# Two-layer transformer trunk with causal mixers, cross attention and gated FFN

A Trainium2 kernel in Tile, and a series of changes to it. Each change is traced through the code, then its result is given.

The kernel runs two layers, each a causal mixer, a cross attention and a gated feed-forward block, on 256 tokens held as eight [128, 256] residual slices of four tiles. Weights arrive by DMA in `block` (the first one in `raw0`), are split into a high and a low float32r part by ScalarE and VectorE, and TensorE accumulates three products per tile in PSUM; PE follows the written order while the other engines are scheduled by Tile, which also sets every semaphore. `Stats` gathers sums of squares for the RMS norms, `Pipe` delays the attention steps by a few ticks, and `Stick`, `Soft` and `Cross` are the three kinds of head. Tiles of one tag in one pool share that tag's slots, so a pool needs the sum over its tags of slots times tile bytes, each tile padded to 32 B per partition. The Trainium skill's SBUF page gives about 208 KiB per partition for all pools: 224 KiB less 16 KiB of DMA scratch, which is 212,992 B.

## The inputs

The reference program's inputs, by name, type and shape:

~~~text
x: float32 [1, 256, 1024]
mem: float32 [1, 256, 1024]
positions: int32 [1, 256]
norm_mix_g: float32 [2, 1024]
norm_xa_g: float32 [2, 1024]
norm_mem_g: float32 [2, 1024]
norm_ffn_g: float32 [2, 1024]
ab_w_in: float32 [1, 1024, 3072]
ab_w_out: float32 [1, 1024, 1024]
fox_w_in: float32 [1, 1024, 3088]
fox_b_f: float32 [1, 16]
fox_w_out: float32 [1, 1024, 1024]
xa_w_q: float32 [2, 1024, 256]
xa_w_kv: float32 [2, 1024, 512]
xa_w_out: float32 [2, 256, 1024]
ffn_w_up: float32 [2, 1024, 5632]
ffn_conv_w: float32 [2, 3, 5632]
ffn_conv_b: float32 [2, 5632]
ffn_w_down: float32 [2, 2816, 1024]
final_norm_g: float32 [1024]
~~~

## The kernel

This version passes the check below.

~~~python
from contextlib import ExitStack
import numpy as np
import concourse.bass as bass
import concourse.tile as tile
from concourse import mybir
from concourse._compat import with_exitstack
F32 = mybir.dt.float32
F32R = mybir.dt.float32r
BF16 = mybir.dt.bfloat16
I32 = mybir.dt.int32
AF = mybir.ActivationFunctionType
ALU = mybir.AluOpType
AX = mybir.AxisListType
P = 128
T = 256
D = 1024
KD = D // P
DH = 64
DFF = 2816
KF = DFF // P
BLK = 1024
WARM = 9
RAW = 4
LATER = -200
LATE = ((2, 3), (2, 2), (2, 2))
EPS = 1e-6
SCALE = DH ** -0.5
MASKED = -1e30
G_MIX, G_XA, G_MEM, G_FFN, G_FIN = 0, 16, 32, 48, 64
C_CONV = 72
C_BF = C_CONV + 2 * 4 * 2 * KF
C_FREQ = C_BF + 1
N_SMALL = C_FREQ + 1
PAD_SMALL = (2048 - 128 - 32) // 4
K_ID, K_ONE, K_TRI, K_NONE, K_ROT, K_MASK = 0, 128, 256, 384, 512, 640
N_CONST = 640 + 128 + 384
DOWN = ((0, 8), (8, 15), (15, 22))
TWO_PI = 6.283185307179586
MAGIC = 12582912.0
def _pieces():
    rest, out = TWO_PI, []
    for bits in (8, 8, 8, 24):
        e = int(np.floor(np.log2(rest)))
        q = 2.0 ** (e - bits + 1)
        c = float(np.floor(rest / q) * q)
        out.append(c)
        rest -= c
    return out
class Block:
    def __init__(self, hi, lo):
        self.hi = hi
        self.lo = lo
@with_exitstack
def trunk(ctx: ExitStack, tc: tile.TileContext, a: dict, out: bass.AP):
    nc = tc.nc
    pool = lambda name, bufs=1, **kw: ctx.enter_context(tc.tile_pool(name=name, bufs=bufs, **kw))
    cst = pool("cst")
    def shift(n):
        pool(f"shift{len(shifts)}").tile([P, n // 4], F32, name=f"shift{len(shifts)}")
        shifts.append(n)
    shifts = []
    wraw = pool("wraw", 7)
    act = pool("act", 1)
    shift(64)
    qkv = pool("qkv", 1)
    shift(32)
    parts = pool("parts", 1)
    shift(32)
    xin = pool("xin", 1)
    shift(64)
    wsp = pool("wsp", 5)
    tmp = pool("tmp", 2)
    tiny = pool("tiny", 2)
    psA = pool("psA", 2, space=bass.MemoryType.PSUM)
    psS = pool("psS", 4, space=bass.MemoryType.PSUM)
    psO = pool("psO", 1, space=bass.MemoryType.PSUM)
    psM = pool("psM", 1, space=bass.MemoryType.PSUM)
    NX, NG, NP = 8, 16, 12
    def bank(pl, tag, width=512):
        return pl.tile([P, 512], F32, tag=tag, name=tag)[:, :width]
    def accA():
        return bank(psA, "acc", T)
    def accS():
        return bank(psS, "sc", T)
    def order(later, earlier):
        tc.add_manual_dep(later.ins, earlier.ins.name,
                          mybir.DependencyInfo(mybir.DependencyClass.NoSync, mybir.DependencyReason.DATA),
                          reason="order")
    fences = []
    def fence(skip, on_act, on_dve):
        fences.append([skip, on_act, on_dve])
    def block(src, cols=BLK, pieces=2):
        raw = wraw.tile([P, BLK], F32, tag="raw", name="raw")
        hi = wsp.tile([P, BLK], F32R, tag="whi", name="whi")
        lo = wsp.tile([P, BLK], F32R, tag="wlo", name="wlo")
        nc.sync.dma_start(raw[:, :cols], src)
        step = cols // pieces
        for c in range(0, cols, step):
            s = slice(c, c + step)
            i = nc.scalar.activation(hi[:, s], raw[:, s], AF.Copy)
            j = nc.vector.tensor_sub(lo[:, s], raw[:, s], hi[:, s].bitcast(F32))
            for skip, on_act, on_dve in fences:
                if -4 < skip <= 0:
                    order(i, on_act)
                    order(j, on_dve)
        for f in fences:
            f[0] -= 1
        return Block(hi, lo)
    h2 = [act.tile([P, 2 * T], F32, tag=f"h{k}", name=f"h{k}") for k in range(KD // 2)]
    h = [h2[k // 2][:, (k % 2) * T:(k % 2 + 1) * T] for k in range(KD)]
    small = cst.tile([P, PAD_SMALL], F32, name="small")
    half = cst.tile([P, 2], F32, name="half")
    const = cst.tile([P, N_CONST], F32, name="const")
    raw0 = wraw.tile([P, BLK], F32, tag="raw", name="raw")
    nc.sync.dma_start(small[:, :C_CONV], a["small"][:, :C_CONV])
    for k in range(KD // 2):
        s = slice(k * 2 * P, (k + 1) * 2 * P)
        nc.sync.dma_start(raw0[:, s], a["ab_in"][0][:, s])
        nc.sync.dma_start(h2[k], a["x"][:, k * 2 * T:(k + 1) * 2 * T])
    ident = const[:, K_ID:K_ID + P]
    signs = cst.tile([P, 2 * P], F32R, name="signs")
    tri, negones = signs[:, :P], signs[:, P:]
    ones = const[:, K_ONE:K_ONE + P]
    rot = const[:, K_ROT:K_ROT + P]
    nc.gpsimd.memset(half, -0.5)
    cmask = const[:, K_MASK + P:K_MASK + P + 384]
    masks = cst.tile([P, 2 * P], BF16, name="masks")
    identb, strict = masks[:, :P], masks[:, P:]
    def late_constants():
        nc.sync.dma_start(const[:, T:], a["const"][:, T:])
        nc.sync.dma_start(small[:, C_CONV:N_SMALL], a["small"][:, C_CONV:])
        nc.vector.tensor_copy(signs, const[:, K_TRI:K_TRI + 2 * P])
        nc.vector.tensor_copy(identb, ident)
        nc.vector.tensor_copy(strict, const[:, K_MASK:K_MASK + P])
    def col(c):
        return small[:, c:c + 1]
    def split_ps(ps, hi, lo):
        nc.scalar.activation(hi, ps, AF.Copy)
        nc.vector.tensor_sub(lo, ps, hi.bitcast(F32))
    def split_scaled(src, g, hi, lo):
        return (nc.scalar.activation(hi, src, AF.Copy, scale=g),
                nc.vector.scalar_tensor_tensor(lo, src, g, hi.bitcast(F32), op0=ALU.mult, op1=ALU.subtract))
    def act_pair(tag, bufs):
        pl = xin if tag == "x" else act
        return (pl.tile([P, T], F32R, tag=tag + "h", name=tag + "h", bufs=bufs),
                pl.tile([P, T], F32R, tag=tag + "l", name=tag + "l", bufs=bufs))
    def normed(src, g0, tag, bufs, skip=None):
        res = []
        for k in range(KD):
            hi, lo = act_pair(tag, bufs)
            i = split_scaled(src[k], col(g0 + k), hi, lo)
            res.append((hi, lo))
        if skip is not None:
            fence(skip, *i)
        return res
    def first_split():
        hi = wsp.tile([P, BLK], F32R, tag="whi", name="whi")
        lo = wsp.tile([P, BLK], F32R, tag="wlo", name="wlo")
        res = []
        for k in range(KD):
            if k % 2 == 0:
                s = slice(k * P, (k + 2) * P)
                nc.scalar.activation(hi[:, s], raw0[:, s], AF.Copy)
                nc.vector.tensor_sub(lo[:, s], raw0[:, s], hi[:, s].bitcast(F32))
            res.append(act_pair("x", NX))
            split_scaled(h[k], col(G_MIX + k), *res[k])
        return Block(hi, lo), res
    def warm_up():
        w = tmp.tile([P, 512], BF16, tag="rt", name="warm", bufs=2)
        nc.vector.memset(w, 0.0)
        ps = bank(psM, "misc")
        for _ in range(WARM):
            nc.tensor.matmul(ps, w[:, :P], w, start=True, stop=True)
    class Stats:
        def __init__(self, keep=""):
            self.n, self.keep = 0, keep
            self.acc = self.row = self.col = None
        def add(self, t):
            sq = tmp.tile([P, T], F32, tag="sq", name="sq", bufs=3)
            nc.scalar.activation(sq, t, AF.Square)
            self.n += 1
            if self.n == KD:
                self.parts = [self.acc, sq]
            else:
                if self.acc is not None:
                    nc.gpsimd.tensor_tensor(sq, sq, self.acc, op=ALU.add)
                self.acc = sq
        def add_wide(self, t):
            sq = tmp.tile([P, 2 * T], F32, tag="wide", name="sq", bufs=5)
            nc.scalar.activation(sq, t, AF.Square)
            if self.acc is not None:
                nc.vector.tensor_add(sq, sq, self.acc)
            self.acc = sq
            self.parts = [sq[:, :T], sq[:, T:]]
        def sums(self, row=True):
            ps = bank(psM, "misc")
            for t in range(2):
                for i, p in enumerate(self.parts):
                    nc.tensor.matmul(ps[:, 2 * t:2 * t + 1], p[:, t * P:(t + 1) * P], ones[:, 0:1], start=i == 0,
                                     stop=i == 1)
            ms = tiny.tile([P, 2], F32, tag="ms", name="ms")
            nc.vector.tensor_scalar(ms, ps[:, 0:4:2], 1.0 / D, EPS, op0=ALU.mult, op1=ALU.add)
            bufs = 1 if self.keep else 2
            self.col = tiny.tile([P, 2], F32, tag="rcol" + self.keep, name="rcol", bufs=bufs)
            nc.gpsimd.tensor_tensor(self.col, ms, half, op=ALU.pow)
            if not row:
                return
            self.dg = tmp.tile([P, T], F32, tag="diag", name="diag", bufs=1)
            for t in range(2):
                nc.vector.tensor_scalar(self.dg[:, t * P:(t + 1) * P], ident, self.col[:, t:t + 1], None, op0=ALU.mult)
        def spread(self):
            ps = bank(psM, "misc")
            nc.tensor.matmul(ps[:, :T], ones, self.dg, start=True, stop=True)
            bufs = 1 if self.keep else 2
            self.row = act.tile([P, T], F32, tag="rrow" + self.keep, name="rrow", bufs=bufs)
            nc.scalar.copy(self.row, ps[:, :T])
    def proj(b, off, xs, ps, first=True, last=True, m=P, hooks={}):
        n = 0
        for k, (xh, xl) in enumerate(xs):
            s = slice(off + k * m, off + k * m + m)
            end = last and k == len(xs) - 1
            for w, x in ((b.hi, xh), (b.hi, xl), (b.lo, xh)):
                nc.tensor.matmul(ps[:m], w[:, s], x, start=first and n == 0, stop=end and w is b.lo)
                n += 1
                if n in hooks:
                    hooks[n]()
        return ps
    def proj_nat(bs, xs, t, ps, hooks={}):
        s = slice(t * P, (t + 1) * P)
        n = 0
        for k, (xh, xl) in enumerate(xs):
            b = bs[k // 4]
            w = slice((k % 4) * T, (k % 4 + 1) * T)
            for x, y in ((xh, b.hi), (xh, b.lo), (xl, b.hi)):
                nc.tensor.matmul(ps, x[:, s], y[:, w], start=n == 0, stop=n == 3 * KD - 1)
                n += 1
                if n in hooks:
                    hooks[n]()
        return ps
    def evac_row(ps, st, tag, bufs, scaled):
        x = qkv.tile([P, T], F32, tag=tag, name=tag, bufs=bufs)
        if scaled:
            nc.vector.scalar_tensor_tensor(x, ps, SCALE, st.row, op0=ALU.mult, op1=ALU.mult)
        else:
            nc.vector.tensor_mul(x, ps, st.row)
        return x
    def evac_col(ps, st, t, tag, bufs):
        x = qkv.tile([P, T], F32, tag=tag, name=tag, bufs=bufs)
        nc.scalar.activation(x, ps, AF.Copy, scale=st.col[:, t:t + 1])
        return x
    def part():
        return parts.tile([P, T], F32R, tag="part", name="part", bufs=NP)
    HALF = (slice(0, DH), slice(DH, P))
    def split_q(x, skip=None):
        res = []
        for n in range(2):
            y, own, far = part(), HALF[n], HALF[1 - n]
            i = nc.scalar.activation(y[own], x[own], AF.Copy)
            j = nc.vector.tensor_sub(y[far], x[own], y[own].bitcast(F32))
            res.append(y)
        if skip is not None:
            fence(skip, i, j)
        return res
    def split_k(x):
        res, lo = [], part()
        for i in range(2):
            y, own, far = part(), HALF[i], HALF[1 - i]
            nc.scalar.activation(y[own], x[own], AF.Copy)
            nc.vector.tensor_copy(y[far], x[own])
            nc.vector.tensor_sub(lo[own], x[own], y[own].bitcast(F32))
            res.append(y)
        return res, lo
    ADD = dict(start=False, stop=True, skip_group_check=True)
    class Stick:
        def __init__(self, i, q, k):
            self.q, self.k, self.lo, self.own = q[i], k[0][i], k[1], HALF[i]
        def products(self):
            z = self.z = bank(psS, "sc", 384)
            q, k, lo, own = self.q, self.k, self.lo, self.own
            nc.tensor.matmul(z[:, 0:T], k[:, 0:P], q[:, 0:T], start=True, stop=True)
            nc.tensor.matmul(z[:, T:384], k[:, P:T], q[:, P:T], **ADD)
            yield
            nc.tensor.matmul(z[:, 0:T], lo[own, 0:P], q[own, 0:T], **ADD)
            yield
            nc.tensor.matmul(z[:, T:384], lo[own, P:T], q[own, P:T], **ADD)
            yield
            for c in (0, T):
                nc.tensor.matmul(z[:, c:c + P], identb, strict, **ADD)
        def scores(self):
            z = self.z
            e = tmp.tile([P, 384], F32, tag="s1", name="s1", bufs=2)
            nc.scalar.activation(e, z, AF.Abs)
            nc.scalar.activation(e, e, AF.Exp, scale=-1.0)
            nc.scalar.activation(e, e, AF.Ln, bias=1.0)
            nc.vector.scalar_tensor_tensor(e, z, 0.0, e, op0=ALU.max, op1=ALU.add)
            self.sp = [tmp.tile([P, 384], F32R, tag="s2", name="s2", bufs=4) for _ in range(2)]
            nc.scalar.activation(self.sp[0], e, AF.Copy)
            nc.vector.tensor_sub(self.sp[1], e, self.sp[0].bitcast(F32))
        def weigh(self):
            z = self.z
            for sp in self.sp:
                nc.tensor.matmul(z[:, 0:T], tri, sp[:, 0:T], **ADD)
                nc.tensor.matmul(z[:, T:384], tri, sp[:, T:384], **ADD)
            for sp in self.sp:
                nc.tensor.matmul(z[:, P:T], negones, sp[:, T:384], **ADD)
            self.pt = tmp.tile([P, 384], F32, tag="pt", name="pt", bufs=3)
            self.last = nc.scalar.activation(self.pt, z, AF.Exp)
    class Soft:
        def __init__(self, i, q, k, decay=None):
            if isinstance(k, tuple):
                self.q, self.k, self.lo, self.own = q[i], k[0][i], k[1], HALF[i]
            else:
                self.q, self.k, self.lo = q[HALF[i]], k[HALF[i]], None
            self.decay = decay
        CUT = ((slice(P, 384), slice(P, T), T), (slice(0, P), slice(0, P), P))
        def products(self):
            s = self.s = bank(psS, "sc", 384)
            q, k, lo = self.q, self.k, self.lo
            for i, (c, qs, n) in enumerate(self.CUT):
                nc.tensor.matmul(s[:, c], q[:, qs], k[:, 0:n], start=i == 0, stop=True, skip_group_check=True)
                if lo is None:
                    yield
            for c, qs, n in self.CUT:
                if lo is None:
                    break
                yield
                own = self.own
                nc.tensor.matmul(s[:, c], q[own, qs], lo[own, 0:n], **ADD)
            for c, qs, n in self.CUT:
                if self.decay is not None:
                    nc.tensor.matmul(s[:, c], self.decay[0][:, qs], self.decay[1][:, 0:n], **ADD)
        def scores(self):
            s, cut = self.s, self.CUT
            mx = tiny.tile([P, 2], F32, tag="mx", name="mx", bufs=3)
            sm = tiny.tile([P, 2], F32, tag="sm", name="sm", bufs=3)
            p = self.p = tmp.tile([P, 384], F32, tag="s2", name="s2", bufs=4)
            for i, (c, _, n) in enumerate(cut):
                nc.vector.tensor_tensor_reduce(p[:, c], s[:, c], cmask[:, c], 1.0, -3.0e38, op0=ALU.add, op1=ALU.max,
                                               accum_out=mx[:, i:i + 1])
            nc.vector.tensor_scalar(mx, mx, -1.0, None, op0=ALU.mult)
            for i, (c, _, _) in enumerate(cut):
                nc.scalar.activation(p[:, c], p[:, c], AF.Exp, bias=mx[:, i:i + 1], accum_out=sm[:, i:i + 1])
            nc.vector.reciprocal(sm, sm)
            for i, (c, _, _) in enumerate(cut):
                nc.vector.tensor_scalar(p[:, c], p[:, c], sm[:, i:i + 1], None, op0=ALU.mult)
        def weigh(self):
            for c in (0, P, T):
                nc.tensor.transpose(self.s[:, c:c + P], self.p[:, c:c + P], ident)
            self.pt = tmp.tile([P, 384], F32, tag="pt", name="pt", bufs=3)
            nc.scalar.copy(self.pt, self.s)
    def both_products(heads):
        steps = [hd.products() for hd in heads]
        while steps:
            steps = [i for i in steps if next(i, i) is not i]
    def heads_out(heads, v, vc):
        po = bank(psO, "po", T)
        for m, (q, c) in enumerate(((slice(0, T), slice(0, T)), (slice(P, T), slice(T, 384)))):
            for i, hd in enumerate(heads):
                nc.tensor.matmul(po[i * DH:(i + 1) * DH, q], v[m][:, vc + i * DH:vc + (i + 1) * DH], hd.pt[:, c],
                                 start=m == 0, stop=m == 1)
        pr = act_pair("g", NG)
        split_ps(po, *pr)
        return pr
    sin = cst.tile([P, T], F32, name="sin")
    cos = cst.tile([P, T], F32, name="cos")
    def rope_angles():
        f = lambda n, dt=F32: act.tile([P, T], dt, tag="gh", name=n, bufs=NG)
        pi, ang, kk, kh = f("ri", I32), f("ra"), f("rk"), f("rh")
        nc.sync.dma_start(pi, a["positions"].partition_broadcast(P))
        eng = nc.vector
        yield
        eng.tensor_copy(ang, pi)
        eng.tensor_scalar(ang, ang, col(C_FREQ), None, op0=ALU.mult)
        for parts in (True, False):
            yield
            eng.tensor_scalar(kk, ang, 1.0 / TWO_PI, MAGIC, op0=ALU.mult, op1=ALU.add)
            eng.tensor_scalar(kk, kk, -MAGIC, None, op0=ALU.add)
            if parts:
                eng.tensor_scalar(kh, kk, MAGIC * 2048.0, -MAGIC * 2048.0, op0=ALU.add, op1=ALU.add)
                eng.tensor_tensor(kk, kk, kh, op=ALU.subtract)
            for c in _pieces():
                yield
                for n in (kh, kk) if parts else (kk,):
                    eng.scalar_tensor_tensor(ang, n, -c, ang, op0=ALU.mult, op1=ALU.add)
        yield
        pi_f = float(np.nextafter(np.float32(np.pi), np.float32(0)))
        eng.tensor_scalar(ang, ang, pi_f, -pi_f, op0=ALU.min, op1=ALU.max)
        angles.append(ang)
    angles = []
    def rope_tables(prev):
        i = nc.scalar.activation(sin, angles[0], AF.Sin)
        order(i, prev)
        order(nc.scalar.activation(cos, angles[0], AF.Sin, scale=0.5), i)
        nc.vector.tensor_tensor(cos, cos, cos, op=ALU.mult)
        nc.vector.tensor_scalar(cos, cos, -2.0, 1.0, op0=ALU.mult, op1=ALU.add)
    def rope(xs):
        ps = bank(psM, "misc")
        for i, x in enumerate(xs):
            nc.tensor.matmul(ps[:, i * T:(i + 1) * T], rot, x, start=True, stop=True)
        for i, x in enumerate(xs):
            t = tmp.tile([P, T], F32, tag="rt", name="rt", bufs=2)
            nc.vector.tensor_mul(t, ps[:, i * T:(i + 1) * T], sin)
            nc.gpsimd.tensor_tensor(x, x, cos, op=ALU.mult)
            nc.vector.tensor_add(x, x, t)
    def decay_rows(ps, st):
        f = lambda n: act.tile([P, T], F32, tag="gh", name=n, bufs=NG)[:16]
        x, e, u, w, one, c = (f(f"f{n}") for n in "xeuw1c")
        nc.gpsimd.memset(one, 1.0)
        nc.vector.tensor_mul(x, ps[:16], st.row[:16])
        nc.vector.tensor_scalar(x, x, small[:16, C_BF:C_BF + 1], None, op0=ALU.add)
        nc.scalar.activation(e, x, AF.Abs)
        nc.scalar.activation(e, e, AF.Exp, scale=-1.0)
        nc.vector.tensor_scalar(u, e, 1.0, None, op0=ALU.add)
        nc.scalar.activation(w, u, AF.Ln)
        nc.vector.scalar_tensor_tensor(u, u, -1.0, e, op0=ALU.add, op1=ALU.subtract)
        nc.vector.tensor_sub(w, w, u)
        nc.vector.scalar_tensor_tensor(x, x, 0.0, w, op0=ALU.min, op1=ALU.subtract)
        nc.vector.tensor_tensor_scan(c, one, x, 0.0, op0=ALU.mult, op1=ALU.add)
        pos, neg = (tmp.tile([P, 3, T], BF16, tag="s2", name=n, bufs=4)[:16] for n in ("pos", "neg"))
        for i in range(3):
            nc.vector.tensor_copy(pos[:, i], c)
            if i < 2:
                nc.vector.tensor_sub(c, c, pos[:, i])
        nc.vector.tensor_scalar(neg, pos, -1.0, None, op0=ALU.mult)
        ct = tmp.tile([P, 4, T], BF16, tag="ct", name="ct", bufs=1)
        cs = tmp.tile([P, 4, T], BF16, tag="cs", name="cs", bufs=1)
        nc.gpsimd.memset(ct, 1.0)
        nc.gpsimd.memset(cs, 1.0)
        for g in range(4):
            for i in range(3):
                nc.sync.dma_start(ct[32 * g + i:32 * g + i + 1], pos[4 * g:4 * g + 4, i])
                nc.sync.dma_start(cs[32 * g + 3 + i:32 * g + 4 + i], neg[4 * g:4 * g + 4, i])
        def rows(hd):
            s = slice(32 * (hd // 4), 32 * (hd // 4) + 6)
            return ct[s, hd % 4], cs[s, hd % 4]
        return rows
    def residual(j, ps, stats):
        nc.vector.tensor_add(h[j], ps, h[j])
        stats.add(h[j])
    class Pipe:
        def __init__(self):
            self.due = []
            self.now = 0
        def at(self, delay, fn):
            self.due.append((self.now + delay, fn))
        def tick(self):
            self.now += 1
            run = [d for d in self.due if d[0] <= self.now]
            self.due = [d for d in self.due if d[0] > self.now]
            for _, fn in run:
                fn()
    mem = Stats("m")
    memT = [cst.tile([P, T], F32, name=f"mem{k}") for k in range(KD)]
    def mixer(layer, st):
        if layer == 0:
            b0, xs = first_split()
            for t in h2:
                st.add_wide(t)
        else:
            xs = normed(h, G_MIX + 8, "x", NX, 3)
        w, w_out = (a["ab_in"], a["ab_out"]) if layer == 0 else (a["fox_in"], a["fox_out"])
        pipe = Pipe()
        outs = [None] * 8
        decay = None
        last = [0]
        def launch(pr, q, k, v, extra):
            turn = layer == 0 and pr >= 4
            late, wd = LATE[layer + 1 if layer or pr > 3 else 0]
            late = max(late + extra, last[0] + 2 - pipe.now)
            last[0] = pipe.now + late
            if turn:
                pipe.at(late - 1, lambda: rope((q, k)))
            heads = []
            if not turn:
                qs, ks = split_q(q), split_k(k)
            def scores():
                qk = (q, k) if turn else (qs, ks)
                for i in range(2):
                    if layer == 0 and pr < 4:
                        heads.append(Stick(i, *qk))
                    else:
                        heads.append(Soft(i, *qk, decay and decay(2 * pr + i)))
                both_products(heads)
                for hd in heads:
                    hd.scores()
            def weigh():
                for hd in heads:
                    hd.weigh()
            def outp():
                outs[pr] = heads_out(heads, v, (pr % 2) * P)
                if layer == 0 and pr == 3:
                    rope_tables(heads[1].last)
            pipe.at(late, scores)
            pipe.at(late + wd, weigh)
            pipe.at(late + wd + 1, outp)
        for g in range(4):
            def pair(i, hooks=({}, {})):
                wi = w[6 * g + 4 * i:6 * g + 4 * i + 2]
                q = proj(block(wi[0]), 0, xs, accA(), hooks=hooks[0])
                if hooks[0]:
                    return q, lambda: proj(block(wi[1]), 0, xs, accA(), hooks=hooks[1])
                q = evac_row(q, st, "q", 3, True)
                pipe.tick()
                k = evac_row(proj(block(wi[1]), 0, xs, accA()), st, "k", 3, False)
                pipe.tick()
                return q, k
            if g == 0 and layer == 0:
                pq = proj(b0, 0, xs, accA())
                b = block(w[1])
                nc.sync.dma_start(const[:, :T], a["const"][:, :T])
                pk = proj(b, 0, xs, accA(), hooks={20: st.sums})
                b = [block(w[2]), block(w[3])]
                pv = [proj_nat(b, xs, 0, accS(), hooks={14: st.spread})]
                late_constants()
                nc.scalar.preload_act_table_set("natural_log_exp_and_others")
                q, k = evac_row(pq, st, "q", 3, True), evac_row(pk, st, "k", 3, False)
                steps = rope_angles()
                next(steps)
                for i in range(12):
                    pipe.at(3 + i // 2, lambda: next(steps, None))
            elif g == 0:
                f = proj(block(a["fox_f"], 8 * 16), 0, xs, bank(psO, "po", T), m=16, hooks={18: st.sums})
                q, more = pair(0, ({12: st.spread}, {}))
                decay = decay_rows(f, st)
                k = more()
                q, k = evac_row(q, st, "q", 3, True), evac_row(k, st, "k", 3, False)
            else:
                q, k = pair(0)
            if layer == 0 and g == 1:
                for i in range(KD):
                    nc.sync.dma_start(memT[i], a["mem"][:, i * T:(i + 1) * T])
                    mem.add(memT[i])
                pipe.at(2, mem.sums)
                pipe.at(3, mem.spread)
            v = []
            launch(2 * g, q, k, v, {(1, 0): 4, (0, 2): 4}.get((layer, g), 0))
            if layer or g:
                b = [block(w[6 * g + 2]), block(w[6 * g + 3])]
                pv = []
            for t in range(2):
                ps = pv[t] if t < len(pv) else proj_nat(b, xs, t, accA())
                v.append(evac_col(ps, st, t, "v", 4))
                pipe.tick()
            if g == 3:
                ms = normed(memT, G_MEM + 8 * layer, "g", NG)
            q, k = pair(1)
            launch(2 * g + 1, q, k, v, 0)
        ks = mem_keys(layer, ms, pipe)
        nst = Stats()
        open_ = []
        j = 0
        while j < 4:
            b = block(w_out[j])
            n = min(7, sum(o is not None for o in outs))
            open_.append((j, b, n, proj(b, 0, outs[:n], (accA, accA, accS, accS)[j](), last=False)))
            j += 1
            pipe.tick()
        assert not pipe.due
        for i, b, n, ps in open_:
            proj(b, n * P, outs[n:], ps, first=False)
            residual(i, ps, nst)
        for i in range(j, KD):
            residual(i, proj(block(w_out[i]), 0, outs, accA()), nst)
        return nst, ms, ks
    def mem_keys(layer, ms, pipe):
        ks = []
        for i in range(2):
            ks.append(split_k(evac_row(proj(block(a["xa_k"][layer, i]), 0, ms, accA()), mem, "mk", 2, False)))
            pipe.tick()
        return ks
    class Cross:
        def __init__(self, i, q, k):
            self.q, self.k, self.lo, self.own = q[i], k[0][i], k[1], HALF[i]
        def products(self):
            s = self.s = bank(psS, "sc")
            for t in range(2):
                nc.tensor.matmul(s[:, t * T:(t + 1) * T], self.q[:, t * P:(t + 1) * P], self.k, start=t == 0,
                                 stop=True, skip_group_check=True)
            for t in range(2):
                yield
                nc.tensor.matmul(s[:, t * T:(t + 1) * T], self.q[self.own, t * P:(t + 1) * P], self.lo[self.own],
                                 **ADD)
        def scores(self):
            s = self.s
            mx = tiny.tile([P, 2], F32, tag="mx", name="mx", bufs=3)
            sm = tiny.tile([P, 2], F32, tag="sm", name="sm", bufs=3)
            nc.vector.tensor_reduce(mx, s.rearrange("p (t m) -> p t m", t=2), AX.X, ALU.max, negate=True)
            p = self.p = tmp.tile([P, 512], F32, tag="wide", name="xp", bufs=5)
            cut = [slice(t * T, (t + 1) * T) for t in range(2)]
            for t, c in enumerate(cut):
                nc.scalar.activation(p[:, c], s[:, c], AF.Exp, bias=mx[:, t:t + 1], accum_out=sm[:, t:t + 1])
            nc.vector.reciprocal(sm, sm)
            for t, c in enumerate(cut):
                nc.vector.tensor_scalar(p[:, c], p[:, c], sm[:, t:t + 1], None, op0=ALU.mult)
        def weigh(self):
            for t in range(2):
                for m in range(2):
                    nc.tensor.transpose(self.s[:, m * T + t * P:m * T + (t + 1) * P],
                                        self.p[:, t * T + m * P:t * T + (m + 1) * P], ident)
            self.pt = tmp.tile([P, 512], F32, tag="wide", name="xpt", bufs=5)
            nc.scalar.copy(self.pt, self.s)
    def cross(layer, st, ms, ks):
        xs = normed(h, G_XA + 8 * layer, "x", NX, 2)
        q0 = proj(block(a["xa_q"][layer, 0]), 0, xs, accA(), hooks={18: st.sums})
        hd = [None] * 4
        def first():
            st.spread()
            q = split_q(evac_row(q0, st, "mq", 2, True), 2)
            hd[0:2] = [Cross(i, q, ks[0]) for i in range(2)]
        q1 = proj(block(a["xa_q"][layer, 1]), 0, xs, accA(), hooks={12: first})
        q = split_q(evac_row(q1, st, "mq", 2, True))
        hd[2:4] = [Cross(i, q, ks[1]) for i in range(2)]
        both_products(hd[:2])
        hd[0].scores()
        hd[1].scores()
        b = [block(a["xa_v"][layer, i]) for i in range(2)]
        v = [evac_col(proj_nat(b, ms, 0, accA()), mem, 0, "mv", 2)]
        both_products(hd[2:])
        hd[2].scores()
        hd[3].scores()
        hd[0].weigh()
        hd[1].weigh()
        v.append(evac_col(proj_nat(b, ms, 1, accA()), mem, 1, "mv", 2))
        def outp(pr):
            po = bank(psM, "misc", T) if pr else bank(psO, "po", T)
            for m in range(2):
                for i in range(2):
                    c = slice((2 * pr + i) * DH, (2 * pr + i + 1) * DH)
                    nc.tensor.matmul(po[i * DH:(i + 1) * DH], v[m][:, c], hd[2 * pr + i].pt[:, m * T:(m + 1) * T],
                                     start=m == 0, stop=m == 1)
            r = act_pair("g", NG)
            split_ps(po, *r)
            return r
        hd[2].weigh()
        hd[3].weigh()
        outs = [outp(0), outp(1)]
        nst = Stats()
        b = [block(a["xa_o"][layer, i]) for i in range(2)]
        part = lambda j, ps, k: proj(b[j // 4], ((j % 4) * 2 + k) * P, [outs[k]], ps, first=k == 0, last=k == 1)
        acc = [part(j, (accA, accA, accS, accS)[j](), 0) for j in range(4)]
        for j in range(KD):
            if j >= 4:
                acc.append(part(j, (accA, accA, accS, accS)[j % 4](), 0))
            residual(j, part(j, acc[j], 1), nst)
        return nst
    def ffn(layer, st):
        xs = normed(h, G_FFN + 8 * layer, "x", NX, 2)
        gs = []
        base = C_CONV + layer * 4 * 2 * KF
        def renorm():
            tags = [(t, n) for t, n in (("q", 3), ("k", 3), ("v", 4), ("mk", 2), ("mq", 2), ("mv", 2)) for _ in range(n)]
            for k in range(KD):
                t = tmp.tile([P, T], F32, tag="sq", name="hr", bufs=3)
                nc.gpsimd.tensor_tensor(t, h[k], st.row, op=ALU.mult)
                hi, lo = (qkv.tile([P, T], F32R, tag=t_, name="xn", bufs=n) for t_, n in tags[2 * k:2 * k + 2])
                split_scaled(t, col(G_FFN + 8 * layer + k), hi, lo)
                xn.append((hi, lo))
        xn = []
        def glu(f, u, c, pss):
            for i in range(2):
                j = base + (i * KF + f) * 4
                o = i * T
                x = pss[i]
                if f < RAW:
                    x = u[:, o:o + T]
                    nc.vector.tensor_mul(x, pss[i], st.row)
                nc.scalar.activation(c[:, o:o + T], x, AF.Identity, scale=col(j + 2), bias=col(j + 3))
                for d in (1, 2):
                    nc.vector.scalar_tensor_tensor(c[:, o + d:o + T], x[:, 0:T - d], col(j + 2 - d),
                                                   c[:, o + d:o + T], op0=ALU.mult, op1=ALU.add)
            gate, val = c[:, 0:T], c[:, T:2 * T]
            nc.scalar.activation(gate, gate, AF.Silu)
            nc.vector.tensor_mul(gate, gate, val)
            pr = (part(), part()) if f < NP // 2 else act_pair("g", NG)
            split_ps(gate, *pr)
            gs.append(pr)
        n = 0
        first = [accA(), accS()]
        fb = [block(a["up"][layer, i], pieces=1) for i in range(2)]
        for k in range(KD):
            for i in range(2):
                proj(fb[i], k * P, xs[k:k + 1], first[i], first=k == 0, last=k == KD - 1)
        for f in range(KF):
            u = tmp.tile([P, 2 * T], F32, tag="wide", name="u", bufs=5) if f < RAW else None
            c = tmp.tile([P, 2 * T], F32, tag="wide", name="c", bufs=5)
            pss = []
            for i in range(2):
                if f == 0:
                    pss.append(first[i])
                    continue
                hooks = ({6: st.sums}, {6: st.spread})[i] if f == 1 else {}
                acc = (accS, accA, accS)[n % 3]()
                n += 1
                pss.append(proj(block(a["up"][layer, 2 * f + i], pieces=1), 0, xs if f < RAW else xn, acc, hooks=hooks))
            if f == 0:
                held = u, c, pss
                continue
            for args in ([(0,) + held] if f == 1 else []) + [(f, u, c, pss)]:
                with tc.high_priority(offset=LATER if f < 6 else 0):
                    glu(*args)
            if f == 1:
                renorm()
        nst = Stats()
        pending = None
        for j in range(KD):
            ps = accA()
            for i, (k0, k1) in enumerate(DOWN):
                b = block(a["down"][layer, j, :, k0 * P:k1 * P], (k1 - k0) * P, pieces=1)
                proj(b, 0, gs[k0:k1], ps, first=i == 0, last=k1 == KF)
                if pending and i == 0:
                    pending()
            residual(j, ps, nst)
            if layer == 1:
                pending = final_tile(j)
        if pending:
            nst.sums(row=False)
            pending()
        return nst
    fin = []
    def final_tile(j):
        hg = tmp.tile([P, T], F32, tag="rt", name="hg", bufs=2)
        nc.vector.tensor_scalar(hg, h[j], col(G_FIN + j), None, op0=ALU.mult)
        def turn():
            if not fin:
                fin.extend(bank(psS, "sc") for _ in range(4))
            for t in range(2):
                o = (j % 4) * P
                nc.tensor.transpose(fin[2 * t + j // 4][:, o:o + P], hg[:, t * P:(t + 1) * P], ident)
        return turn
    with tc.manual_schedule(engines={mybir.EngineType.PE}):
        warm_up()
        st = Stats()
        for layer in range(2):
            st, ms, ks = mixer(layer, st)
            st = cross(layer, st, ms, ks)
            st = ffn(layer, st)
        for i in range(4):
            t, c = i // 2, (i % 2) * 512
            o = tmp.tile([P, 2 * T], F32, tag="wide", name="out", bufs=5)
            if i % 2:
                nc.scalar.activation(o, fin[i], AF.Copy, scale=st.col[:, t:t + 1])
            else:
                nc.vector.tensor_scalar(o, fin[i], st.col[:, t:t + 1], None, op0=ALU.mult)
            nc.sync.dma_start(out[t * P:(t + 1) * P, c:c + 512], o)
def _layout(inp):
    c = np.ascontiguousarray
    def kt(w):
        return w.reshape(w.shape[0] // P, P, w.shape[1]).transpose(1, 0, 2)
    def tiles(w, js):
        k = kt(w)
        return np.concatenate([k[:, :, j * P:(j + 1) * P].reshape(P, -1) for j in js], axis=1)
    def qkv(w):
        k = kt(w)
        out = []
        for g in range(4):
            out += [tiles(w, [j]) for j in (2 * g, KD + 2 * g)]
            out += [k[:, i:i + 4, 2 * D + g * T:2 * D + (g + 1) * T].reshape(P, -1) for i in (0, 4)]
            out += [tiles(w, [j]) for j in (2 * g + 1, KD + 2 * g + 1)]
        return c(np.stack(out))
    d = {}
    d["x"] = c(kt(inp["x"][0].T).reshape(P, -1))
    d["mem"] = c(kt(inp["mem"][0].T).reshape(P, -1))
    d["positions"] = c(inp["positions"][0])
    d["ab_in"] = qkv(inp["ab_w_in"][0])
    fox = inp["fox_w_in"][0]
    d["fox_in"] = qkv(fox[:, :3 * D])
    d["fox_f"] = c(kt(fox[:, 3 * D:]).reshape(P, -1))
    for n, w in (("ab_out", inp["ab_w_out"][0]), ("fox_out", inp["fox_w_out"][0])):
        d[n] = c(np.stack([tiles(w, [j]) for j in range(KD)]))
    st = lambda f, ws: c(np.stack([np.stack(f(w)) for w in ws]))
    d["xa_q"] = st(lambda w: [tiles(w, [j]) for j in range(2)], inp["xa_w_q"])
    d["xa_k"] = st(lambda w: [tiles(w, [j]) for j in range(2)], inp["xa_w_kv"])
    d["xa_v"] = st(lambda w: [kt(w[:, T:])[:, i:i + 4].reshape(P, -1) for i in (0, 4)], inp["xa_w_kv"])
    d["xa_o"] = st(lambda w: [tiles(w, range(i, i + 4)) for i in (0, 4)], inp["xa_w_out"])
    d["up"] = st(lambda w: [tiles(w, [i * KF + f]) for f in range(KF) for i in range(2)], inp["ffn_w_up"])
    d["down"] = st(lambda w: [tiles(w, [j]) for j in range(KD)], inp["ffn_w_down"])
    small = np.zeros((P, N_SMALL), np.float32)
    vec = lambda v: v.reshape(-1, P).T
    for base, n in ((G_MIX, "norm_mix_g"), (G_XA, "norm_xa_g"), (G_MEM, "norm_mem_g"), (G_FFN, "norm_ffn_g")):
        for l in range(2):
            small[:, base + 8 * l:base + 8 * l + 8] = vec(inp[n][l])
    small[:, G_FIN:G_FIN + 8] = vec(inp["final_norm_g"])
    for l in range(2):
        for i in range(4):
            v = inp["ffn_conv_w"][l, i] if i < 3 else inp["ffn_conv_b"][l]
            small[:, C_CONV + l * 8 * KF + i:C_CONV + (l + 1) * 8 * KF:4] = vec(v)
    small[:16, C_BF] = inp["fox_b_f"][0]
    freq = (10000.0 ** (-np.arange(DH // 2) / (DH // 2))).astype(np.float32)
    small[:, C_FREQ] = np.tile(freq, 4)
    d["small"] = small
    const = np.zeros((P, N_CONST), np.float32)
    i = np.arange(P)
    const[:, K_ID:K_ID + P] = np.eye(P)
    const[:, K_TRI:K_TRI + P] = np.where(i[:, None] >= i[None, :], -1.0, 0.0)
    const[:, K_NONE:K_NONE + P] = -1.0
    const[:, K_ONE:K_ONE + P] = 1.0
    for m in range(P):
        if m % DH < DH // 2:
            const[m + DH // 2, K_ROT + m] = -1.0
        else:
            const[m - DH // 2, K_ROT + m] = 1.0
    const[:, K_MASK:K_MASK + P] = np.where(i[:, None] >= i[None, :], MASKED, 0.0)
    for j in (P, P + T):
        const[:, K_MASK + j:K_MASK + j + P] = np.where(i[:, None] >= i[None, :], 0.0, MASKED)
    d["const"] = const
    return d
def kernel(**inputs):
    import concourse.bacc as bacc
    from concourse.bass_utils import run_bass_kernel_spmd
    inp = {k: np.asarray(v) for k, v in inputs.items()}
    arrays = _layout(inp)
    nc = bacc.Bacc("TRN2", target_bir_lowering=False, num_devices=1)
    aps = {n: nc.dram_tensor(n, v.shape, mybir.dt.from_np(v.dtype), kind="ExternalInput").ap()
           for n, v in arrays.items()}
    out = nc.dram_tensor("out", (T, D), F32, kind="ExternalOutput").ap()
    with tile.TileContext(nc) as tc:
        trunk(tc, aps, out)
    r = run_bass_kernel_spmd(nc, [arrays], core_ids=[0])
    return r.results[0]["out"].reshape(1, T, D)
~~~

## The check

Each version is built for the chip and then run in the instruction-level simulator with its race detector on. The run must end, and the outputs must be finite and agree with the reference within bounds. A version can fail by a data race (a PSUM bank conflict among them), a semaphore race, a deadlock, NaN or inf, wrong values, a read of memory that it has not written, or a refusal by the build. The simulator fills memory that was never written with NaN and refuses most reads of bytes that still belong to an earlier tile. Tile gives a tile its slot at its first write; tiles of one tag take their slots in the order in which the code first writes them, while other ready work may be reordered; a deadlock over slots is found when the kernel is built.

## Change 1, to the kernel above

~~~diff
--- before.py
+++ after.py
@@ -108,8 +108,7 @@
         return Block(hi, lo)
     h2 = [act.tile([P, 2 * T], F32, tag=f"h{k}", name=f"h{k}") for k in range(KD // 2)]
     h = [h2[k // 2][:, (k % 2) * T:(k % 2 + 1) * T] for k in range(KD)]
-    small = cst.tile([P, PAD_SMALL], F32, name="small")
-    half = cst.tile([P, 2], F32, name="half")
+    small = cst.tile([P, N_SMALL], F32, name="small")
     const = cst.tile([P, N_CONST], F32, name="const")
     raw0 = wraw.tile([P, BLK], F32, tag="raw", name="raw")
     nc.sync.dma_start(small[:, :C_CONV], a["small"][:, :C_CONV])
@@ -122,6 +121,7 @@
     tri, negones = signs[:, :P], signs[:, P:]
     ones = const[:, K_ONE:K_ONE + P]
     rot = const[:, K_ROT:K_ROT + P]
+    half = cst.tile([P, 2], F32, name="half")
     nc.gpsimd.memset(half, -0.5)
     cmask = const[:, K_MASK + P:K_MASK + P + 384]
     masks = cst.tile([P, 2 * P], BF16, name="masks")
~~~

The change sizes `small` at `N_SMALL` columns instead of `PAD_SMALL` and moves the allocation of `half` below `const` and `signs`. Two things are to be checked: whether every column of `small` that `col`, `decay_rows` and `late_constants` touch lies inside the narrower tile and is loaded before its read, and whether `half` is filled by its `memset` before `sums` reads it.

`N_SMALL` is 426: 72 gain columns, 352 convolution columns, then `C_BF` = 424 and `C_FREQ` = 425. The largest gain index is `G_FIN` + 7 = 71, and the largest in `glu` is 72 + 176 + (22 + 21)·4 + 3 = 423. The first load writes columns 0–71, traced before `first_split` reads `col(G_MIX + k)`. `late_constants` writes `small[:, C_CONV:N_SMALL]`, 354 columns from a 354-column source, and is called before `steps = rope_angles()`, `decay_rows` and `glu`. Every read lies inside the tile and depends on a load traced before it. The tile pads to 1728 B instead of 1888, so `cst` shrinks by 160 B and later pools stay 32-byte aligned.

`half` has one writer, `nc.gpsimd.memset(half, -0.5)`, which fills both columns on all 128 partitions and stands right after the new allocation. Its reader is `nc.gpsimd.tensor_tensor(self.col, ms, half, op=ALU.pow)`, first reached from the hook `{20: st.sums}`. Tile records that read-after-write dependency, and no other tile shares the slot of `half`, so the exponent is in place at every `sums`.

Verdict: it passes the check.

Result: the version passed the check.

## Change 2, to the kernel above

~~~diff
--- before.py
+++ after.py
@@ -331,8 +331,8 @@
                     nc.tensor.matmul(s[:, c], self.decay[0][:, qs], self.decay[1][:, 0:n], **ADD)
         def scores(self):
             s, cut = self.s, self.CUT
-            mx = tiny.tile([P, 2], F32, tag="mx", name="mx", bufs=3)
-            sm = tiny.tile([P, 2], F32, tag="sm", name="sm", bufs=3)
+            mx = tmp.tile([P, 2], F32, tag="mx", name="mx", bufs=3)
+            sm = tmp.tile([P, 2], F32, tag="sm", name="sm", bufs=3)
             p = self.p = tmp.tile([P, 384], F32, tag="s2", name="s2", bufs=4)
             for i, (c, _, n) in enumerate(cut):
                 nc.vector.tensor_tensor_reduce(p[:, c], s[:, c], cmask[:, c], 1.0, -3.0e38, op0=ALU.add, op1=ALU.max,
~~~

The change takes the `mx` and `sm` tiles of `Soft.scores` from `tmp` instead of `tiny`, with the same tags and three buffers each, while `Cross.scores` keeps `tiny`. Two things are to be checked: whether three slots of each tag in `tmp` cover the `Soft` heads alive together, and whether `tmp` with the added tags still fits in SBUF beside the other pools.

In `Soft.scores` both small tiles are local. `mx` is last read as the bias of the second `AF.Exp`, `sm` by the second `nc.vector.tensor_scalar(p[:, c], ...)`; `weigh` reads neither of them. `launch` builds two heads and `for hd in heads:` scores them in turn, so one pair takes two of the three slots of each tag. A fourth head takes the first head's slot, whose readers all stand earlier in the code and need nothing from the fourth. `Cross.scores` draws on `tiny`, whose `mx` and `sm` are separate slots.

Each 8 B tile pads to 32 B, so `tmp` gains 6 × 32 = 192 B on 34,304, giving 34,496. `tiny` keeps eleven slots, 352 B. The rest is `cst` 18,304, shifts 192, `wraw` 28,672, `act` 44,032, `qkv` 16,384, `parts` 12,288, `xin` 16,384 and `wsp` 40,960, together 177,216 B. The sum is 212,064 B, under the about 212,800 B of a partition.

Verdict: it passes the check.

Result: the version passed the check.

## Change 3, on top of change 2

~~~diff
--- before.py
+++ after.py
@@ -141,9 +141,8 @@
         return (nc.scalar.activation(hi, src, AF.Copy, scale=g),
                 nc.vector.scalar_tensor_tensor(lo, src, g, hi.bitcast(F32), op0=ALU.mult, op1=ALU.subtract))
     def act_pair(tag, bufs):
-        pl = xin if tag == "x" else act
-        return (pl.tile([P, T], F32R, tag=tag + "h", name=tag + "h", bufs=bufs),
-                pl.tile([P, T], F32R, tag=tag + "l", name=tag + "l", bufs=bufs))
+        return (act.tile([P, T], F32R, tag=tag + "h", name=tag + "h", bufs=bufs),
+                act.tile([P, T], F32R, tag=tag + "l", name=tag + "l", bufs=bufs))
     def normed(src, g0, tag, bufs, skip=None):
         res = []
         for k in range(KD):
@@ -198,10 +197,10 @@
                 for i, p in enumerate(self.parts):
                     nc.tensor.matmul(ps[:, 2 * t:2 * t + 1], p[:, t * P:(t + 1) * P], ones[:, 0:1], start=i == 0,
                                      stop=i == 1)
-            ms = tiny.tile([P, 2], F32, tag="ms", name="ms")
+            ms = tmp.tile([P, 2], F32, tag="ms", name="ms")
             nc.vector.tensor_scalar(ms, ps[:, 0:4:2], 1.0 / D, EPS, op0=ALU.mult, op1=ALU.add)
             bufs = 1 if self.keep else 2
-            self.col = tiny.tile([P, 2], F32, tag="rcol" + self.keep, name="rcol", bufs=bufs)
+            self.col = act.tile([P, 2], F32, tag="rcol" + self.keep, name="rcol", bufs=bufs)
             nc.gpsimd.tensor_tensor(self.col, ms, half, op=ALU.pow)
             if not row:
                 return
@@ -582,8 +581,8 @@
                                  **ADD)
         def scores(self):
             s = self.s
-            mx = tiny.tile([P, 2], F32, tag="mx", name="mx", bufs=3)
-            sm = tiny.tile([P, 2], F32, tag="sm", name="sm", bufs=3)
+            mx = tmp.tile([P, 2], F32, tag="mx", name="mx", bufs=3)
+            sm = tmp.tile([P, 2], F32, tag="sm", name="sm", bufs=3)
             nc.vector.tensor_reduce(mx, s.rearrange("p (t m) -> p t m", t=2), AX.X, ALU.max, negate=True)
             p = self.p = tmp.tile([P, 512], F32, tag="wide", name="xp", bufs=5)
             cut = [slice(t * T, (t + 1) * T) for t in range(2)]
@@ -652,7 +651,7 @@
             for k in range(KD):
                 t = tmp.tile([P, T], F32, tag="sq", name="hr", bufs=3)
                 nc.gpsimd.tensor_tensor(t, h[k], st.row, op=ALU.mult)
-                hi, lo = (qkv.tile([P, T], F32R, tag=t_, name="xn", bufs=n) for t_, n in tags[2 * k:2 * k + 2])
+                hi, lo = (tmp.tile([P, T], F32R, tag=t_, name="xn", bufs=n) for t_, n in tags[2 * k:2 * k + 2])
                 split_scaled(t, col(G_FFN + 8 * layer + k), hi, lo)
                 xn.append((hi, lo))
         xn = []
~~~

The change allocates the `x` pairs and `rcol` from `act`, `ms` and the `mx` and `sm` of `Cross.scores` from `tmp`, and the `xn` tiles of `renorm` from `tmp` instead of `qkv`. Two things are to be checked: whether each `rcol` slot in `act` outlives its last reader, and whether SBUF holds the `renorm` tags in `tmp` together with the `evac_row` and `evac_col` tags in `qkv`.

`rcol` keeps two slots and `rcolm` one; only the pool is different. A `Stats` column is read by the `diag` products in `sums`, by the `evac_col` calls of the mixer and, for `rcolm`, of `cross`, and at the end by the output scaling. Each phase makes one `rcol`, and the last `ffn` a second one for the output, so the mixer's slot returns in the following `ffn`, after all its `v` evacuations. `rcolm` is written once. These slots hold.

`renorm` now requests the tags `q` 3, `k` 3, `v` 4, `mk` 2, `mq` 2 and `mv` 2 from `tmp`: sixteen tiles of 1024 B, or 16,384 B. `evac_row` and `evac_col` still request the same six tags from `qkv`, so `qkv` keeps its own 16,384 B. `tmp` becomes 34,304 + 16,384 + 64 for `ms` + 192 for `mx` and `sm` = 50,944 B. Ahead of it stand `cst` 18,304, shifts 192, `wraw` 28,672, `act` 60,512 with the `x` pairs and `rcol`, `qkv` 16,384, `parts` 12,288 and `wsp` 40,960: 177,312 B. Of 212,992 B that leaves at most 35,680 B, so `tmp` cannot be placed.

Verdict: the build refuses it.

Result: the version was refused by the build.

~~~text
ValueError: Not enough space for pool "tmp" with 49.75 kb per partition, max_allocated=0 in MemoryType.SB. There was 34.6875 kb per partition left
  Pool allocated at kernel.py:56
  line 816, in kernel: trunk(tc, aps, out)
~~~

## Change 4, on top of change 2

~~~diff
--- before.py
+++ after.py
@@ -31,7 +31,6 @@
 C_BF = C_CONV + 2 * 4 * 2 * KF
 C_FREQ = C_BF + 1
 N_SMALL = C_FREQ + 1
-PAD_SMALL = (2048 - 128 - 32) // 4
 K_ID, K_ONE, K_TRI, K_NONE, K_ROT, K_MASK = 0, 128, 256, 384, 512, 640
 N_CONST = 640 + 128 + 384
 DOWN = ((0, 8), (8, 15), (15, 22))
@@ -55,22 +54,10 @@
     nc = tc.nc
     pool = lambda name, bufs=1, **kw: ctx.enter_context(tc.tile_pool(name=name, bufs=bufs, **kw))
     cst = pool("cst")
-    def shift(n):
-        pool(f"shift{len(shifts)}").tile([P, n // 4], F32, name=f"shift{len(shifts)}")
-        shifts.append(n)
-    shifts = []
     wraw = pool("wraw", 7)
+    wsp = pool("wsp", 5)
     act = pool("act", 1)
-    shift(64)
-    qkv = pool("qkv", 1)
-    shift(32)
-    parts = pool("parts", 1)
-    shift(32)
-    xin = pool("xin", 1)
-    shift(64)
-    wsp = pool("wsp", 5)
     tmp = pool("tmp", 2)
-    tiny = pool("tiny", 2)
     psA = pool("psA", 2, space=bass.MemoryType.PSUM)
     psS = pool("psS", 4, space=bass.MemoryType.PSUM)
     psO = pool("psO", 1, space=bass.MemoryType.PSUM)
@@ -108,8 +95,7 @@
         return Block(hi, lo)
     h2 = [act.tile([P, 2 * T], F32, tag=f"h{k}", name=f"h{k}") for k in range(KD // 2)]
     h = [h2[k // 2][:, (k % 2) * T:(k % 2 + 1) * T] for k in range(KD)]
-    small = cst.tile([P, PAD_SMALL], F32, name="small")
-    half = cst.tile([P, 2], F32, name="half")
+    small = cst.tile([P, N_SMALL], F32, name="small")
     const = cst.tile([P, N_CONST], F32, name="const")
     raw0 = wraw.tile([P, BLK], F32, tag="raw", name="raw")
     nc.sync.dma_start(small[:, :C_CONV], a["small"][:, :C_CONV])
@@ -122,13 +108,14 @@
     tri, negones = signs[:, :P], signs[:, P:]
     ones = const[:, K_ONE:K_ONE + P]
     rot = const[:, K_ROT:K_ROT + P]
+    half = cst.tile([P, 2], F32, name="half")
     nc.gpsimd.memset(half, -0.5)
     cmask = const[:, K_MASK + P:K_MASK + P + 384]
     masks = cst.tile([P, 2 * P], BF16, name="masks")
     identb, strict = masks[:, :P], masks[:, P:]
     def late_constants():
         nc.sync.dma_start(const[:, T:], a["const"][:, T:])
-        nc.sync.dma_start(small[:, C_CONV:N_SMALL], a["small"][:, C_CONV:])
+        nc.sync.dma_start(small[:, C_CONV:], a["small"][:, C_CONV:])
         nc.vector.tensor_copy(signs, const[:, K_TRI:K_TRI + 2 * P])
         nc.vector.tensor_copy(identb, ident)
         nc.vector.tensor_copy(strict, const[:, K_MASK:K_MASK + P])
@@ -141,9 +128,8 @@
         return (nc.scalar.activation(hi, src, AF.Copy, scale=g),
                 nc.vector.scalar_tensor_tensor(lo, src, g, hi.bitcast(F32), op0=ALU.mult, op1=ALU.subtract))
     def act_pair(tag, bufs):
-        pl = xin if tag == "x" else act
-        return (pl.tile([P, T], F32R, tag=tag + "h", name=tag + "h", bufs=bufs),
-                pl.tile([P, T], F32R, tag=tag + "l", name=tag + "l", bufs=bufs))
+        return (act.tile([P, T], F32R, tag=tag + "h", name=tag + "h", bufs=bufs),
+                act.tile([P, T], F32R, tag=tag + "l", name=tag + "l", bufs=bufs))
     def normed(src, g0, tag, bufs, skip=None):
         res = []
         for k in range(KD):
@@ -198,10 +184,10 @@
                 for i, p in enumerate(self.parts):
                     nc.tensor.matmul(ps[:, 2 * t:2 * t + 1], p[:, t * P:(t + 1) * P], ones[:, 0:1], start=i == 0,
                                      stop=i == 1)
-            ms = tiny.tile([P, 2], F32, tag="ms", name="ms")
+            ms = tmp.tile([P, 2], F32, tag="ms", name="ms")
             nc.vector.tensor_scalar(ms, ps[:, 0:4:2], 1.0 / D, EPS, op0=ALU.mult, op1=ALU.add)
             bufs = 1 if self.keep else 2
-            self.col = tiny.tile([P, 2], F32, tag="rcol" + self.keep, name="rcol", bufs=bufs)
+            self.col = act.tile([P, 2], F32, tag="rcol" + self.keep, name="rcol", bufs=bufs)
             nc.gpsimd.tensor_tensor(self.col, ms, half, op=ALU.pow)
             if not row:
                 return
@@ -238,18 +224,18 @@
                     hooks[n]()
         return ps
     def evac_row(ps, st, tag, bufs, scaled):
-        x = qkv.tile([P, T], F32, tag=tag, name=tag, bufs=bufs)
+        x = tmp.tile([P, T], F32, tag=tag, name=tag, bufs=bufs)
         if scaled:
             nc.vector.scalar_tensor_tensor(x, ps, SCALE, st.row, op0=ALU.mult, op1=ALU.mult)
         else:
             nc.vector.tensor_mul(x, ps, st.row)
         return x
     def evac_col(ps, st, t, tag, bufs):
-        x = qkv.tile([P, T], F32, tag=tag, name=tag, bufs=bufs)
+        x = tmp.tile([P, T], F32, tag=tag, name=tag, bufs=bufs)
         nc.scalar.activation(x, ps, AF.Copy, scale=st.col[:, t:t + 1])
         return x
     def part():
-        return parts.tile([P, T], F32R, tag="part", name="part", bufs=NP)
+        return act.tile([P, T], F32R, tag="part", name="part", bufs=NP)
     HALF = (slice(0, DH), slice(DH, P))
     def split_q(x, skip=None):
         res = []
@@ -582,8 +568,8 @@
                                  **ADD)
         def scores(self):
             s = self.s
-            mx = tiny.tile([P, 2], F32, tag="mx", name="mx", bufs=3)
-            sm = tiny.tile([P, 2], F32, tag="sm", name="sm", bufs=3)
+            mx = tmp.tile([P, 2], F32, tag="mx", name="mx", bufs=3)
+            sm = tmp.tile([P, 2], F32, tag="sm", name="sm", bufs=3)
             nc.vector.tensor_reduce(mx, s.rearrange("p (t m) -> p t m", t=2), AX.X, ALU.max, negate=True)
             p = self.p = tmp.tile([P, 512], F32, tag="wide", name="xp", bufs=5)
             cut = [slice(t * T, (t + 1) * T) for t in range(2)]
@@ -652,7 +638,7 @@
             for k in range(KD):
                 t = tmp.tile([P, T], F32, tag="sq", name="hr", bufs=3)
                 nc.gpsimd.tensor_tensor(t, h[k], st.row, op=ALU.mult)
-                hi, lo = (qkv.tile([P, T], F32R, tag=t_, name="xn", bufs=n) for t_, n in tags[2 * k:2 * k + 2])
+                hi, lo = (tmp.tile([P, T], F32R, tag=t_, name="xn", bufs=n) for t_, n in tags[2 * k:2 * k + 2])
                 split_scaled(t, col(G_FFN + 8 * layer + k), hi, lo)
                 xn.append((hi, lo))
         xn = []
~~~

The change removes the `shift`, `qkv`, `parts`, `xin` and `tiny` pools, moves the tiles of the last four into `act` and `tmp`, reorders `wsp`, and sizes `small` at `N_SMALL`. Two things are to be checked: whether the `xn` tiles of `renorm` share slots in `tmp` only with `evac_row` and `evac_col` tiles already released, and whether every tile and tag has a remaining pool whose total fits SBUF.

`renorm` requests `q` 3, `k` 3, `v` 4, `mk` 2, `mq` 2 and `mv` 2 times, exactly the slot counts, so all sixteen `xn` tiles can live at once. It runs at `f == 1` of `ffn`. The earlier holders are read by `split_q`, `split_k`, `rope`, the score matmuls, `heads_out` and the `outp` of `cross`, all traced before `ffn`; `assert not pipe.due` shows the mixer's delayed steps were issued. The last `xn` readers are the `up` products from `f` = 4 on, which precede the next mixer's first `evac_row`. Each slot waits only on earlier code.

Each tag has a home: `x`, `part` and `rcol` in `act`; `ms`, `mx`, `sm` and the six shared tags in `tmp`. `act` is 44,032 + 16,384 + 12,288 + 96 = 72,800 B. `tmp` is 34,304 + 16,384 + 256 = 50,944 B, its six tags counted once because no second pool holds them. With `cst` 18,144, `wraw` 28,672 and `wsp` 40,960 the total is 211,520 B, below about 212,800. `small[:, C_CONV:]` is 354 columns, like its source.

Verdict: it passes the check.

Result: the version passed the check.

## Change 5, to the kernel above

~~~diff
--- before.py
+++ after.py
@@ -141,9 +141,8 @@
         return (nc.scalar.activation(hi, src, AF.Copy, scale=g),
                 nc.vector.scalar_tensor_tensor(lo, src, g, hi.bitcast(F32), op0=ALU.mult, op1=ALU.subtract))
     def act_pair(tag, bufs):
-        pl = xin if tag == "x" else act
-        return (pl.tile([P, T], F32R, tag=tag + "h", name=tag + "h", bufs=bufs),
-                pl.tile([P, T], F32R, tag=tag + "l", name=tag + "l", bufs=bufs))
+        return (act.tile([P, T], F32R, tag=tag + "h", name=tag + "h", bufs=bufs),
+                act.tile([P, T], F32R, tag=tag + "l", name=tag + "l", bufs=bufs))
     def normed(src, g0, tag, bufs, skip=None):
         res = []
         for k in range(KD):
@@ -198,10 +197,10 @@
                 for i, p in enumerate(self.parts):
                     nc.tensor.matmul(ps[:, 2 * t:2 * t + 1], p[:, t * P:(t + 1) * P], ones[:, 0:1], start=i == 0,
                                      stop=i == 1)
-            ms = tiny.tile([P, 2], F32, tag="ms", name="ms")
+            ms = tmp.tile([P, 2], F32, tag="ms", name="ms")
             nc.vector.tensor_scalar(ms, ps[:, 0:4:2], 1.0 / D, EPS, op0=ALU.mult, op1=ALU.add)
             bufs = 1 if self.keep else 2
-            self.col = tiny.tile([P, 2], F32, tag="rcol" + self.keep, name="rcol", bufs=bufs)
+            self.col = act.tile([P, 2], F32, tag="rcol" + self.keep, name="rcol", bufs=bufs)
             nc.gpsimd.tensor_tensor(self.col, ms, half, op=ALU.pow)
             if not row:
                 return
~~~

The change allocates the `x` pairs of `act_pair` from `act` instead of `xin`, `ms` from `tmp` instead of `tiny`, and `rcol` from `act` instead of `tiny`. Two things are to be checked: whether SBUF holds the larger `act` and `tmp` beside the remaining pools, and whether the `xh`, `xl` and `rcol` slots in `act` are reused only after their last readers.

The `x` pairs are 8 + 8 tiles of 1024 B, so 16,384 B leave `xin`, which then holds nothing, and enter `act`. `rcol` with two slots and `rcolm` with one add 96 B there: 44,032 + 16,384 + 96 = 60,512 B. `ms` adds 64 B to `tmp`, making 34,368, and `tiny` drops to 192 B for `mx` and `sm`. With `cst` 18,304, shifts 192, `wraw` 28,672, `qkv` 16,384, `parts` 12,288 and `wsp` 40,960 the sum is 211,872 B against about 212,800; tiles only changed pools.

`first_split` and each `normed` call with tag `x` make eight pairs, one per slot of `xh` and `xl`. A new set is first written in the next phase, and the old set's last readers, the `proj` and `proj_nat` matmuls, are all traced earlier. Each phase makes one `rcol`, and the last `ffn` a second one for the output; two slots mean the mixer's returns in `ffn`, after the mixer's last `evac_col`. `rcolm` is written once and stays for both `cross` calls. Tile makes each new first write wait for those readers.

Verdict: it passes the check.

Result: the version passed the check.

## Change 6, on top of change 2

~~~diff
--- before.py
+++ after.py
@@ -331,8 +331,8 @@
                     nc.tensor.matmul(s[:, c], self.decay[0][:, qs], self.decay[1][:, 0:n], **ADD)
         def scores(self):
             s, cut = self.s, self.CUT
-            mx = tmp.tile([P, 2], F32, tag="mx", name="mx", bufs=3)
-            sm = tmp.tile([P, 2], F32, tag="sm", name="sm", bufs=3)
+            mx = tiny.tile([P, 2], F32, tag="mx", name="mx", bufs=3)
+            sm = tiny.tile([P, 2], F32, tag="sm", name="sm", bufs=3)
             p = self.p = tmp.tile([P, 384], F32, tag="s2", name="s2", bufs=4)
             for i, (c, _, n) in enumerate(cut):
                 nc.vector.tensor_tensor_reduce(p[:, c], s[:, c], cmask[:, c], 1.0, -3.0e38, op0=ALU.add, op1=ALU.max,
@@ -582,8 +582,8 @@
                                  **ADD)
         def scores(self):
             s = self.s
-            mx = tiny.tile([P, 2], F32, tag="mx", name="mx", bufs=3)
-            sm = tiny.tile([P, 2], F32, tag="sm", name="sm", bufs=3)
+            mx = tmp.tile([P, 2], F32, tag="mx", name="mx", bufs=3)
+            sm = tmp.tile([P, 2], F32, tag="sm", name="sm", bufs=3)
             nc.vector.tensor_reduce(mx, s.rearrange("p (t m) -> p t m", t=2), AX.X, ALU.max, negate=True)
             p = self.p = tmp.tile([P, 512], F32, tag="wide", name="xp", bufs=5)
             cut = [slice(t * T, (t + 1) * T) for t in range(2)]
@@ -652,7 +652,7 @@
             for k in range(KD):
                 t = tmp.tile([P, T], F32, tag="sq", name="hr", bufs=3)
                 nc.gpsimd.tensor_tensor(t, h[k], st.row, op=ALU.mult)
-                hi, lo = (qkv.tile([P, T], F32R, tag=t_, name="xn", bufs=n) for t_, n in tags[2 * k:2 * k + 2])
+                hi, lo = (tmp.tile([P, T], F32R, tag=t_, name="xn", bufs=n) for t_, n in tags[2 * k:2 * k + 2])
                 split_scaled(t, col(G_FFN + 8 * layer + k), hi, lo)
                 xn.append((hi, lo))
         xn = []
~~~

The change returns `mx` and `sm` of `Soft.scores` to `tiny`, takes those of `Cross.scores` from `tmp`, and takes the `xn` tiles of `renorm` from `tmp` instead of `qkv`. Two things are to be checked: whether SBUF has room for the `renorm` tags in `tmp` while `qkv` keeps its own, and whether three `mx` and `sm` slots in `tmp` serve the four `Cross` heads.

`renorm` builds `tags` as `q` 3, `k` 3, `v` 4, `mk` 2, `mq` 2 and `mv` 2, so its `tmp.tile` calls create sixteen slots of 1024 B, 16,384 B, in `tmp`. `evac_row` and `evac_col` still call `qkv.tile` with the same six names; a tag shares slots only within its pool, so `qkv` keeps 16,384 B as well. `tmp` was 34,304 B without small tiles; with the `xn` slots and six padded 32 B slots for `mx` and `sm` it is 50,880 B. The pools opened before it take `cst` 18,304, shifts 192, `wraw` 28,672, `act` 44,032, `qkv` 16,384, `parts` 12,288, `xin` 16,384 and `wsp` 40,960, together 177,216 B. The sum is 228,096 B, and a partition offers at most 212,992.

Each `Cross` head's `mx` is last read by its second `AF.Exp` and its `sm` by its second `tensor_scalar`, inside `scores`. The fourth head takes the first head's slots, read earlier in the code, so three suffice. At least 15,104 B are missing, which leaves `tmp` without a place.

Verdict: the build refuses it.

Result: the version was refused by the build.

~~~text
ValueError: Not enough space for pool "tmp" with 49.6875 kb per partition, max_allocated=0 in MemoryType.SB. There was 34.78125 kb per partition left
  Pool allocated at kernel.py:56
  line 817, in kernel: trunk(tc, aps, out)
~~~
